# A change to a kernel

A Trainium2 kernel in raw Bass for eight cores. Each change is traced through the code before it is run; then its result is given, and at the end why.

## The inputs

From the reference program:

~~~python
D_MODEL = 1024
BATCH = 8
SEQ = 2048
DEPTH = 2
DEC_BATCH = 128
DEC_SEQ = 4
PAST_LEN = 16384
PAGE_SIZE = 128
EXPAND = 2
E_A = EXPAND * D_MODEL
HEAD_K = 128
N_HEADS_A = E_A // HEAD_K
HEAD_V = E_A // N_HEADS_A
CHUNK_A = 64
E_B = EXPAND * D_MODEL
CHUNK_B = 128
GROUP_B = 128
N_GROUPS_B = E_B // GROUP_B
N_A_LAYERS = (DEPTH + 1) // 2
N_B_LAYERS = DEPTH // 2
ALPHA = (2 * DEPTH) ** 0.25
BETA = (8 * DEPTH) ** -0.25
LN_EPS = 1e-5
kernel_name = "hgrn2_chunk_gmlp_hybrid_step"
def setup_inputs(seed: int = 0) -> dict:
    key = jax.random.key(seed)
    ks = jax.random.split(key, 16)
    nrm = jax.random.normal
    f32 = jnp.float32
    return {
        "x_prompt": nrm(ks[0], (BATCH, SEQ, D_MODEL), f32),
        "x_sample": nrm(ks[1], (DEC_BATCH, DEC_SEQ, D_MODEL), f32),
        "state_hgrn": 0.5 * nrm(ks[2], (N_A_LAYERS, DEC_BATCH, N_HEADS_A, HEAD_K, HEAD_V), f32),
        "w_in_a": nrm(ks[3], (N_A_LAYERS, D_MODEL, 4 * E_A), f32) * D_MODEL ** -0.5,
        "lb_logits_a": 0.1 * nrm(ks[4], (N_A_LAYERS + 1, N_HEADS_A * HEAD_K), f32),
        "gnorm_a": 1.0 + 0.02 * nrm(ks[5], (N_A_LAYERS, E_A), f32),
        "w_out_a": nrm(ks[6], (N_A_LAYERS, E_A, D_MODEL), f32) * (E_A ** -0.5 * BETA),
        "w_in_b": nrm(ks[7], (N_B_LAYERS, D_MODEL, 3 * E_B), f32) * D_MODEL ** -0.5,
        "lnv_g_b": 1.0 + 0.02 * nrm(ks[8], (N_B_LAYERS, E_B), f32),
        "lnv_b_b": 0.02 * nrm(ks[9], (N_B_LAYERS, E_B), f32),
        "w_s_b": nrm(ks[10], (N_B_LAYERS, N_GROUPS_B, CHUNK_B, CHUNK_B), f32) * CHUNK_B ** -0.5,
        "b_s_b": 1.0 + 0.02 * nrm(ks[11], (N_B_LAYERS, N_GROUPS_B, CHUNK_B), f32),
        "w_out_b": nrm(ks[12], (N_B_LAYERS, E_B, D_MODEL), f32) * (E_B ** -0.5 * BETA),
        "ln_g": 1.0 + 0.02 * nrm(ks[13], (DEPTH, D_MODEL), f32),
        "ln_b": 0.02 * nrm(ks[14], (DEPTH, D_MODEL), f32),
    }
~~~

## The kernel

This version passes the check below. Parts that the changes do not touch are left out, as marked.

~~~python
import math
from contextlib import ExitStack
import numpy as np
import concourse.bass as bass
import concourse.mybir as mybir
from concourse.bass_utils import run_bass_kernel_spmd
F32 = mybir.dt.float32
BF16 = mybir.dt.bfloat16
AF = mybir.ActivationFunctionType
ALU = mybir.AluOpType
NCORES = 8
D = 1024
SEQ = 2048
NS = 16
NSTOK = 64
H = 16
ALPHA = 4.0 ** 0.25
EPS = 1e-5
SETS = {"tanh": ("silu", "gelu", "exp"), "silu": ("silu",), "gelu": ("gelu",), "ln": ("nle",), "exp": ("nle", "exp")}
ENGINES = ("pe", "act", "dve", "pool", "sp")
class Buf:
    def __init__(self, name, ap, space=None, lo=0, hi=0):
# ... lines 23 to 37 left out
    def __getitem__(self, k):
        return self.ap[k]
class Bank:
    def __init__(self, ps, front):
        self.ps = ps
        self.front = front
        self.lw = None
        self.rd = []
        self.peers = [self]
        self.bank = None
        self.left = 0
        self.ops = []
    def v(self, n=512, p=128, j=0, p0=0):
        return self.ps[p0:p0 + p, self.bank * 512 + j:self.bank * 512 + j + n]
class Op:
# ... lines 53 to 58 left out
        self.dma = dma
# ... lines 60 to 64 left out
        self.port = False
# ... lines 66 to 70 left out
class Plan:
    EPOCH = 3000
    RESERVE = 3
    SLACK = 0.25
    LAT = 0.05
    TABLE = 1.28
    DMALAT = 2.0
    DMABW = 200.0e3
    def __init__(self, nc, es):
        self.nc = nc
        self.es = es
        self.ops = []
        self.nsem = 0
        self.eng = {"pe": nc.tensor, "act": nc.scalar, "dve": nc.vector, "pool": nc.gpsimd, "sp": nc.sync}
        self.order = []
    def newsem(self, tag):
        self.nsem += 1
        return self.es.enter_context(self.nc.semaphore("s%s%d" % (tag, self.nsem)))
    def rec(self, e, fns, reads, writes, cost, fset=None, dma=False, port=False):
        op = Op(len(self.ops), e, fns, cost, fset, dma)
        op.port = port or (e == "pool" and not dma)
# ... lines 92 to 119 left out
        return op
    def dma(self, q, out, in_, sbuf, load, nbytes, is_out=False, early=0, after=None):
        op = self.rec(q, [lambda eng: eng.dma_start(out=out, in_=in_)], () if load else (sbuf,),
                      (sbuf,) if load else (), 0.6 if q == "pool" else 0.15, None, True)
        op.nbytes = nbytes
        op.sbuf = sbuf
        op.is_out = is_out
        op.prio -= early
        if after is not None:
            op.deps.add(after)
        if sbuf.lastdma is not None:
            op.deps.add(sbuf.lastdma)
        sbuf.lastdma = op.i
        return op
# ... lines 134 to 213 left out
    def emit(self):
# ... lines 215 to 269 left out
        for sval, sem in fin.values():
            self.eng["sp"].wait_ge(sem, sval)
def c_act(n):
    return 0.17 + 0.00084 * n
def c_dve(n):
    return 0.14 + 0.00107 * n
def c_pool(n):
    return 0.1 + 0.0023 * n
def c_mm(n):
    return max(0.045, 0.004 + n * 0.00045)
def MM(out, lhsT, rhs, start, stop):
    return lambda t: t.matmul(out(), lhsT=lhsT, rhs=rhs, start=start, stop=stop, skip_group_check=True)
def build_nc():
    nc = bass.Bass("TRN2", target_bir_lowering=False)
    def din(name, shape):
        return nc.dram_tensor(name, list(shape), F32, kind="ExternalInput").ap()
    def dout(name, shape):
        return nc.dram_tensor(name, list(shape), F32, kind="ExternalOutput").ap()
# ... lines 288 to 293 left out
    wv = din("wv", [128, 8 * 2048])
# ... lines 295 to 297 left out
    bs = din("bs", [1, 16 * 128])
    bss = din("bss", [1, 16 * 64])
# ... lines 300 to 303 left out
    lvbc = din("lvbc", [1, 2048])
# ... lines 305 to 311 left out
    with ExitStack() as es:
        S = Plan(nc, es)
        def raw(name, shape, dt):
            return es.enter_context(nc.sbuf_tensor(name, list(shape), dt))
        def sb(name, shape, dt):
            return Buf(name, raw(name, shape, dt))
        def P(fn, reads, writes, cost):
            return S.op("pool", fn, reads, writes, cost)
        def V(fn, reads, writes, cost, port=False):
            return S.rec("dve", [fn], reads, writes, cost, port=port)
        def A(fn, reads, writes, cost, fset=None):
            return S.op("act", fn, reads, writes, cost, fset)
        def T(fns, reads, writes, cost):
            return S.rec("pe", fns, reads, writes, cost)
        S.op = lambda e, fn, reads, writes, cost, fset=None: S.rec(e, [fn], reads, writes, cost, fset)
        PS = es.enter_context(nc.psum_tensor("PS", [128, 4096], F32))
        def bank(front=False):
            return Bank(PS, front)
        xt_raw = raw("XT", [128, 8, 1024], BF16)
        XT = [Buf("XT%d" % i, xt_raw[:, :, i * 128:(i + 1) * 128]) for i in range(8)]
        XTS = sb("XTS", [128, 8, 64], BF16)
        ot_raw = raw("OT", [128, 16, 1024], BF16)
        OT = [[Buf("OT%d_%d" % (g, i), None) for i in range(8)] for g in range(16)]
        ots_raw = raw("OTS", [128, 16, 64], BF16)
        OTS = [Buf("OTS%d" % g, None) for g in range(16)]
        wh_raw = raw("WH", [128, 4, 2048], BF16)
        WH = [Buf("WH%d" % k, wh_raw[:, k, :]) for k in range(4)]
        wb_raw = raw("WBIG", [128, 8, 2048], BF16)
        WBIG = [Buf("WB%d" % k, wb_raw[:, k, :]) for k in range(8)]
        sc_raw = raw("SC", [128, 16, 128], F32)
        SC = [Buf("SC%d" % h, sc_raw[:, h, :]) for h in range(H)]
        identF = sb("identF", [128, 128], F32)
        identB = sb("identB", [128, 128], BF16)
        onesB = sb("onesB", [128, 128], BF16)
        maskU = sb("maskU", [128, 128], F32)
        maskS = sb("maskS", [64, 64], F32)
        rowsel = sb("rowsel", [64, 16], BF16)
        scm = sb("scm", [128, 65], F32)
        rmS = sb("rmS", [128, 64], F32)
        lbc = sb("lbc", [128, 5 * 16 + 8], F32)
        gnc = sb("gnc", [128, 16], F32)
        WST = sb("WST", [128, 16 * 128], BF16)
        WSM = sb("WSM", [64, 16 * 64], BF16)
        LNG = sb("LNG", [128, 1024], F32)
        LNB = sb("LNB", [128, 1024], F32)
        GB = sb("GB", [128, 2048], BF16)
        RR = sb("RR", [128, 1024], BF16)
        RRS = sb("RRS", [128, 512], BF16)
        LL = sb("LL", [128, 1024], BF16)
        SCO = [sb("SCO%d" % i, [128, 4, 128], BF16) for i in range(2)]
        ARN = 18720
        arena = raw("ARENA", [128, ARN], F32)
        space = []
        class Carver:
            def __init__(self, off=0):
                self.off = off
            def get(self, name, shape, dt):
                n = int(np.prod(shape[1:]))
                words = n if dt is F32 else (n + 1) // 2
                lo = self.off
                self.off += words
                assert self.off <= ARN, (name, self.off)
                ap = arena[:, lo:lo + words]
                if dt is BF16:
                    ap = ap.bitcast(BF16)
                if len(shape) == 3:
                    ap = ap.rearrange("p (a b) -> p a b", b=shape[2])
                return Buf(name, ap, space, lo, lo + words)
        c0v = Carver(0)
        S0 = [[c0v.get("S0_%d%d" % (k, hf), [128, 1024], F32) for hf in range(2)] for k in range(2)]
        F = {}
        def f32(nm, k):
            F[nm, k] = c0v.get("%s%d" % (nm, k), [128, 512], F32)
        def b16(nm, k):
            F[nm, k] = c0v.get("%s%d" % (nm, k), [128, 512], BF16)
# ... lines 387 to 389 left out
        VM = c0v.get("VM", [128, 2048], BF16)
# ... lines 391 to 402 left out
        for k in range(2):
# ... lines 404 to 406 left out
            b16("Tb", k)
            F["Pst", k] = c0v.get("Pst%d" % k, [128, 5, 128], F32)
        for k in range(3):
            F["gin", k] = c0v.get("gin%d" % k, [128, 8], F32)
            F["G", k] = c0v.get("G%d" % k, [128, 8], F32)
        SF = {}
        for k in range(1):
            for nm in ("tg", "lf", "C", "rs"):
                SF[nm, k] = c0v.get("s%s%d" % (nm, k), [128, 64], F32)
            for nm in ("A", "B", "Sc", "osq"):
                SF[nm, k] = c0v.get("s%s%d" % (nm, k), [128, 64], BF16)
            for nm in ("V", "Ke"):
                SF[nm, k] = c0v.get("s%s%d" % (nm, k), [128, 128], BF16)
            SF["G", k] = c0v.get("sG%d" % k, [128, 16], F32)
        c1v = Carver(0)
        VG = [c1v.get("VG%d" % k, [128, 2048], F32) for k in range(2)]
        off = c1v.off
        NG = [c1v.get("NG%d" % k, [128, 2048], BF16) for k in range(2)]
        XIN = [c1v.get("XIN%d" % k, [128, 1024], F32) for k in range(2)]
        X1 = [c1v.get("X1_%d" % k, [128, 1024], F32) for k in range(9)]
        STT = [c1v.get("st%d" % k, [128, 40], F32) for k in range(4)]
        c2v = Carver(off)
        TT = [[c2v.get("T%d_%d" % (k, j), [128, 512], F32) for j in range(2)] for k in range(4)]
        c3v = Carver(off + 2048)
        GBF = [[c3v.get("gb%d_%d" % (k, j), [128, 512], F32) for j in range(2)] for k in range(2)]
        XST = [S0[0][0], S0[0][1], S0[1][0], S0[1][1]]
        P(lambda g: g.memset(identF[:], 0.0), (), (identF,), 0.3)
        P(lambda g: g.affine_select(out=identF[:], in_=identF[:], pattern=[[-1, 128]], compare_op=ALU.not_equal,
                                    fill=1.0, base=0, channel_multiplier=1), (identF,), (identF,), 0.5)
        P(lambda g: g.tensor_copy(out=identB[:], in_=identF[:]), (identF,), (identB,), 0.3)
        P(lambda g: g.memset(onesB[:], 1.0), (), (onesB,), 0.3)
        P(lambda g: g.memset(maskU[:], 1.0), (), (maskU,), 0.3)
        P(lambda g: g.affine_select(out=maskU[:], in_=maskU[:], pattern=[[1, 128]], compare_op=ALU.is_ge,
                                    fill=0.0, base=0, channel_multiplier=-1), (maskU,), (maskU,), 0.5)
        P(lambda g: g.memset(maskS[:], 1.0), (), (maskS,), 0.3)
        mS3 = maskS[:].rearrange("p (a b) -> p a b", b=4)
        P(lambda g: g.affine_select(out=mS3, in_=mS3, pattern=[[4, 16], [1, 4]], compare_op=ALU.is_ge,
                                    fill=0.0, base=0, channel_multiplier=-1), (maskS,), (maskS,), 0.5)
        P(lambda g: g.affine_select(out=mS3, in_=mS3, pattern=[[-4, 16], [0, 4]], compare_op=ALU.is_ge,
                                    fill=0.0, base=0, channel_multiplier=1), (maskS,), (maskS,), 0.5)
        P(lambda g: g.memset(rowsel[:], 1.0), (), (rowsel,), 0.3)
        P(lambda g: g.affine_select(out=rowsel[:], in_=rowsel[:], pattern=[[-4, 16]], compare_op=ALU.is_ge,
# ... lines 449 to 459 left out
        S.dma("sp", gnc[:], gnm[:, :], gnc, True, 8192)
        V(lambda v: v.tensor_tensor(out=lbc[:, 32:48], in0=lbc[:, 0:16], in1=lbc[:, 16:32], op=ALU.subtract), (lbc,), (lbc,), 0.2)
        A(lambda a: a.activation(out=lbc[:, 32:48], in_=lbc[:, 32:48], func=AF.Tanh, scale=0.5), (lbc,), (lbc,), 0.2, "tanh")
        V(lambda v: v.tensor_scalar(out=lbc[:, 0:16], in0=lbc[:, 32:48], scalar1=0.25, scalar2=0.75, op0=ALU.mult, op1=ALU.add), (lbc,), (lbc,), 0.2)
        V(lambda v: v.tensor_scalar(out=lbc[:, 16:32], in0=lbc[:, 32:48], scalar1=-0.25, scalar2=0.25, op0=ALU.mult, op1=ALU.add), (lbc,), (lbc,), 0.2)
        V(lambda v: v.tensor_scalar(out=lbc[:, 48:64], in0=lbc[:, 32:48], scalar1=0.25, scalar2=-0.25, op0=ALU.mult, op1=ALU.add), (lbc,), (lbc,), 0.2)
        V(lambda v: v.memset(lbc[:, 80:81], EPS), (lbc,), (lbc,), 0.1)
        A(lambda a: a.activation(out=lbc[:, 64:80], in_=lbc[:, 16:32], func=AF.Ln), (lbc,), (lbc,), 0.2, "ln")
        epsc = lbc[:, 80:81]
        def lnload(l):
            S.dma("sp", LNG[:], lng[l, 0, :].partition_broadcast(128), LNG, True, 524288)
            S.dma("sp", LNB[:], lnb[l, 0, :].partition_broadcast(128), LNB, True, 524288)
        def x_tile(j, row0, stg):
            rows = 128 if j < 8 else 64
            src = xp[row0:row0 + rows, :] if j < 8 else xs[0:rows, :]
            S.dma("sp", stg[0:rows, 0:1024], src, stg, True, rows * 4096, early=400)
            transposes(j, stg, 0)
        def transposes(j, stg, which):
            rows = 128 if j < 8 else 64
            for half in range(2):
                b = bank(True)
                T([lambda t, kc=half * 4 + q, q=q, b=b: t.transpose(b.v(rows, 128, q * 128), stg[0:rows, kc * 128:(kc + 1) * 128],
                                                                   identF[0:rows, 0:rows]) for q in range(4)],
                  (stg, identF), (b,), 0.48)
                xb = XT[j] if j < 8 else XTS
                dst = xb[:, half * 4:half * 4 + 4, :]
                if half == 0:
                    A(lambda a, b=b, dst=dst: a.activation(out=dst, in_=b.v().rearrange("p (a b) -> p a b", b=128)[:, :, 0:rows], func=AF.Copy),
                      (b,), (xb,), c_act(rows * 4))
                else:
                    V(lambda v, b=b, dst=dst: v.tensor_copy(out=dst, in_=b.v().rearrange("p (a b) -> p a b", b=128)[:, :, 0:rows]),
                      (b,), (xb,), c_dve(rows * 4))
        def wia_load(h):
            for hf in range(2):
                w = WH[(h % 2) * 2 + hf]
                S.dma("pool", w[:].rearrange("p (a b) -> p a b", b=512), wia[h, :, hf * 2048:(hf + 1) * 2048].rearrange("p (a b) -> p a b", b=512),
                      w, True, 1 << 20, early=300)
        def wuz_load(g):
            w = WH[g % 4]
            S.dma("pool", w[:].rearrange("p (a b) -> p a b", b=512), wuz[g].rearrange("p (a b) -> p a b", b=512), w, True, 1 << 20, early=200)
        def wbig_load(src, k, early=0, after=None):
            w = WBIG[k]
            S.dma("pool", w[:].rearrange("p (a b) -> p a b", b=512), src[:, k * 2048:(k + 1) * 2048].rearrange("p (a b) -> p a b", b=512),
                  w, True, 1 << 20, early=early, after=after)
        def l0_front(h, N, xt, xbufs, f, samp):
            Wk = [WH[(h % 2) * 2], WH[(h % 2) * 2 + 1]]
            W3 = wh_raw[:, (h % 2) * 2:(h % 2) * 2 + 2, :].rearrange("p a (k c) -> p (a k) c", c=512)
            c0 = lbc[:, h:h + 1]
            nc1 = lbc[:, 48 + h:49 + h]
            def proj(sl):
                b = bank(True)
                T([MM(lambda b=b: b.v(N), W3[:, kc, sl * 128:(sl + 1) * 128], xt[:, kc, :], kc == 0, kc == 7) for kc in range(8)],
                  (*Wk, *xbufs), (b,), 8 * c_mm(N))
                return b
            tg, lf = f["tg"], f["lf"]
            tz = proj(1)
            A(lambda a: a.activation(out=tz.v(N), in_=tz.v(N), func=AF.Tanh, scale=-0.5), (tz,), (tz,), c_act(N), "tanh")
            tq = proj(0)
            A(lambda a: a.activation(out=tq.v(N), in_=tq.v(N), func=AF.Silu), (tq,), (tq,), c_act(N), "silu")
            b = proj(3)
            A(lambda a, b=b: a.activation(out=tg[:, 0:N], in_=b.v(N), func=AF.Silu), (b,), (tg,), c_act(N), "silu")
            A(lambda a: a.activation(out=lf[:, 0:N], in_=tz.v(N), func=AF.Ln, scale=nc1, bias=c0), (tz, lbc), (lf,), c_act(N) + 0.2, "ln")
            ntile = 1 if samp else 4
            rows = 64 if samp else 128
            b = bank(True)
            T([MM(lambda b=b, ti=ti: b.v(128, rows, ti * 128), xt[:, kc, ti * 128:ti * 128 + rows], W3[:, kc, 256:384],
                  ti == 0 and kc == 0, kc == 7) for ti in range(ntile) for kc in range(8)],
              (*Wk, *xbufs), (b,), ntile * 8 * c_mm(128))
            Vt = f["V"]
            V(lambda v, b=b: v.tensor_copy(out=Vt[0:rows, 0:ntile * 128], in_=b.v(ntile * 128, rows)), (b,), (Vt,), c_dve(ntile * 128))
            return tz, tq
        def l0_prompt(u, sbi, h, bi):
            N = 512
# ... lines 533 to 599 left out
        def l0_out(h, N, f, bo, otb, ot):
            osq, rs, tg = f["osq"], f["rs"], f["tg"]
            A(lambda a: a.activation(out=osq[:, 0:N], in_=bo.v(N), func=AF.Square), (bo,), (osq,), c_act(N))
            b = bank()
            T([MM(lambda: b.v(N), onesB[:], osq[:, 0:N], True, True)], (onesB, osq), (b,), c_mm(N))
            A(lambda a: a.activation(out=rs[:, 0:N], in_=b.v(N), func=AF.Ln, scale=1.0 / 128.0, bias=epsc), (b, lbc), (rs,), c_act(N), "ln")
            A(lambda a: a.activation(out=rs[:, 0:N], in_=rs[:, 0:N], func=AF.Exp, scale=-0.5), (rs,), (rs,), c_act(N), "exp")
            V(lambda v: v.scalar_tensor_tensor(out=rs[:, 0:N], in0=bo.v(N), scalar=gnc[:, h:h + 1], in1=rs[:, 0:N], op0=ALU.mult, op1=ALU.mult),
              (bo, gnc, rs), (rs,), c_dve(N))
            P(lambda e: e.tensor_tensor(out=ot, in0=rs[:, 0:N], in1=tg[:, 0:N], op=ALU.mult), (rs, tg), otb, c_pool(N))
        def l0_sample(h):
            N = 64
# ... lines 612 to 637 left out
            for hf in range(2):
                X = S0[k][hf]
# ... lines 640 to 643 left out
            for hf in range(2):
                X = S0[k][hf]
# ... lines 646 to 651 left out
                P(lambda e, hf=hf, X=X: e.tensor_tensor(out=X[:].rearrange("p (i v) -> p i v", v=128), in0=X[:].rearrange("p (i v) -> p i v", v=128),
                                                        in1=G[:, hf * 8:hf * 8 + 8].rearrange("p (i o) -> p i o", o=1).to_broadcast([128, 8, 128]),
                                                        op=ALU.mult), (X, G), (X,), 1.9)
                S.dma("sp", sso[h, :, hf * 1024:(hf + 1) * 1024], X[:], X, False, 1 << 19, is_out=True)
            l0_out(h, N, f, bo, (OTS[h],), ots_raw[:, h, :])
        def tile_info(ti):
            if ti < 8:
                return 128, ti * 128
            return 64, 0
        def ot_src(ti, e):
            if ti < 8:
                return ot_raw[:, e, ti * 128:(ti + 1) * 128], OT[e][ti]
            return ots_raw[:, e, :], OTS[e]
        cnt = [0]
        def ln_stats(ti, pieces, src, rows, st):
            for c, ap in enumerate(pieces):
                V(lambda v, c=c, ap=ap: v.bn_stats(out=st[0:rows, c * 6:(c + 1) * 6], in_=ap), (src,), (st,), 0.69)
            n = len(pieces)
            V(lambda v: v.bn_aggr(out=st[0:rows, 24:26], in_=st[0:rows, 0:n * 6]), (st,), (st,), 0.23)
            A(lambda a: a.activation(out=st[0:rows, 26:27], in_=st[0:rows, 25:26], func=AF.Ln, scale=1.0, bias=epsc[0:rows, :]), (st, lbc), (st,), 0.25, "ln")
            A(lambda a: a.activation(out=st[0:rows, 26:27], in_=st[0:rows, 26:27], func=AF.Exp, scale=-0.5), (st,), (st,), 0.22, "exp")
        def outproj_ln(ti, resid, dst):
            rows, _ = tile_info(ti)
            st = STT[cnt[0] % 4]
            cnt[0] += 1
            srcs = [ot_src(ti, e) for e in range(16)]
            for nh in range(2):
                b = bank(True)
                T([MM(lambda b=b: b.v(512, rows), srcs[e][0], wb_raw[:, e // 2, (e % 2) * 1024 + nh * 512:(e % 2) * 1024 + nh * 512 + 512],
                      e == 0, e == 15) for e in range(16)], (*[s[1] for s in srcs], *WBIG), (b,), 16 * c_mm(512))
                V(lambda v, b=b, nh=nh: v.scalar_tensor_tensor(out=dst[0:rows, nh * 512:(nh + 1) * 512], in0=resid[0:rows, nh * 512:(nh + 1) * 512],
                                                               scalar=ALPHA, in1=b.v(512, rows), op0=ALU.mult, op1=ALU.add),
                  (resid, b), (dst,), c_dve(512))
            ln_stats(ti, [dst[0:rows, nh * 512:(nh + 1) * 512] for nh in range(2)], dst, rows, st)
            V(lambda v: v.scalar_tensor_tensor(out=dst[0:rows, 0:1024], in0=dst[0:rows, 0:1024], scalar=st[0:rows, 24:25], in1=LNG[0:rows, :],
                                               op0=ALU.subtract, op1=ALU.mult), (dst, st, LNG), (dst,), c_dve(1024), port=True)
            V(lambda v: v.scalar_tensor_tensor(out=dst[0:rows, 0:1024], in0=dst[0:rows, 0:1024], scalar=st[0:rows, 26:27], in1=LNB[0:rows, :],
                                               op0=ALU.mult, op1=ALU.add), (dst, st, LNB), (dst,), c_dve(1024), port=True)
        itz = [0]
        def uz(g, blk, second):
            W = WH[g % 4]
            Wg = W[:].rearrange("p (k c) -> p k c", c=256)
            samp = blk == 2
            N = 64 if samp else 512
            xt = XTS[:] if samp else xt_raw[:, :, blk * 512:(blk + 1) * 512]
            xb = (XTS,) if samp else XT[blk * 4:blk * 4 + 4]
            T2, T3 = TT[itz[0] % 4]
            itz[0] += 1
# ... lines 700 to 713 left out
            else:
                P(lambda e: e.tensor_tensor(out=T2[:, 0:N], in0=T2[:, 0:N], in1=T3[:, 0:N], op=ALU.mult), (T2, T3), (T2,), c_pool(N))
                V(lambda e: e.tensor_tensor(out=ot, in0=ot, in1=T2[:, 0:N], op=ALU.mult), (*ob, T2), ob, c_dve(N), port=True)
        vcnt = [0]
        def v_tile(ti):
            rows, c0_ = tile_info(ti)
            k = vcnt[0] % 2
            vcnt[0] += 1
            vg, ng = VG[k], NG[k]
            st = STT[cnt[0] % 4]
            cnt[0] += 1
            xt = XTS[:] if ti == 8 else xt_raw[:, :, c0_:c0_ + 128]
            xb = XTS if ti == 8 else XT[ti]
            for nb in range(4):
                b = bank(True)
                T([MM(lambda b=b: b.v(512, rows), xt[:, kc, :], wb_raw[:, kc, nb * 512:(nb + 1) * 512], kc == 0, kc == 7) for kc in range(8)],
                  (xb, *WBIG), (b,), 8 * c_mm(512))
                A(lambda a, b=b, nb=nb: a.activation(out=vg[0:rows, nb * 512:(nb + 1) * 512], in_=b.v(512, rows), func=AF.Gelu_apprx_tanh),
                  (b,), (vg,), c_act(512), "gelu")
            ln_stats(ti, [vg[0:rows, nb * 512:(nb + 1) * 512] for nb in range(4)], vg, rows, st)
            V(lambda v: v.scalar_tensor_tensor(out=st[0:rows, 27:28], in0=st[0:rows, 24:25], scalar=-1.0, in1=st[0:rows, 26:27],
                                               op0=ALU.mult, op1=ALU.mult), (st,), (st,), 0.12)
            A(lambda a: a.activation(out=vg[0:rows, :], in_=vg[0:rows, :], func=AF.Identity, scale=st[0:rows, 26:27], bias=st[0:rows, 27:28]),
              (vg, st), (vg,), 1.9)
            P(lambda e: e.tensor_tensor(out=ng[0:rows, :], in0=vg[0:rows, :], in1=GB[0:rows, :], op=ALU.mult), (vg, GB), (ng,), 4.0)
            if ti == 8:
                for nb in range(4):
                    GF, BF = GBF[nb % 2]
                    S.dma("sp", GF[0:64, :], lvg[0, nb * 512:(nb + 1) * 512].partition_broadcast(64), GF, True, 131072)
                    S.dma("sp", BF[0:64, :], lvb[0, nb * 512:(nb + 1) * 512].partition_broadcast(64), BF, True, 131072)
                    P(lambda e, nb=nb, GF=GF: e.tensor_tensor(out=GF[0:64, :], in0=vg[0:64, nb * 512:(nb + 1) * 512], in1=GF[0:64, :], op=ALU.mult),
                      (vg, GF), (GF,), c_pool(512))
                    P(lambda e, GF=GF, BF=BF: e.tensor_tensor(out=GF[0:64, :], in0=GF[0:64, :], in1=BF[0:64, :], op=ALU.add), (GF, BF), (GF,), c_pool(512))
                    S.dma("sp", cvo[:, nb * 512:(nb + 1) * 512], GF[0:64, :], GF, False, 131072, is_out=True)
            tw = rows
            gpb = 512 // tw
            Ws, Rs = (WST, RR) if ti < 8 else (WSM, RRS)
            for j in range(16 // gpb):
                b = bank()
                gs = range(j * gpb, (j + 1) * gpb)
                T([MM(lambda b=b, g=g: b.v(tw, 128, (g % gpb) * tw), ng[0:rows, g * 128:(g + 1) * 128], Ws[0:rows, g * tw:(g + 1) * tw], g % gpb == 0, False)
                   for g in gs] +
                  [MM(lambda b=b, g=g: b.v(tw, 128, (g % gpb) * tw), LL[(g // 8) * 64:(g // 8) * 64 + 2, (g % 8) * 128:(g % 8 + 1) * 128],
                      Rs[(g // 8) * 64:(g // 8) * 64 + 2, (g % 8) * tw:(g % 8 + 1) * tw], False, True) for g in gs],
                  (ng, Ws, LL, Rs), (b,), 2 * gpb * c_mm(tw))
                src = lambda b=b: b.v().rearrange("p (a b) -> p a b", b=tw)
                if ti < 8:
                    ot = ot_raw[:, j * gpb:(j + 1) * gpb, c0_:c0_ + 128]
                    ob = [OT[g][ti] for g in gs]
                else:
                    ot = ots_raw[:, j * gpb:(j + 1) * gpb, :]
                    ob = [OTS[g] for g in gs]
                if j * gpb < 8:
                    V(lambda v, ot=ot, src=src: v.tensor_tensor(out=ot, in0=ot, in1=src(), op=ALU.mult), (*ob, b), ob, c_dve(512))
                else:
                    A(lambda a, ot=ot, src=src: a.activation(out=ot, in_=src(), func=AF.Copy), (b,), ob, c_act(512))
        for sbi in range(2):
            if sbi == 0:
                x_tile(0, 0, XST[0])
                wia_load(0)
                for j in range(1, 4):
# ... lines 775 to 784 left out
            for h in range(H):
# ... lines 786 to 791 left out
                if sbi == 1:
                    S.dma("sp", spo[h], SC[h][:], SC[h], False, 65536, is_out=True)
                if h // 8 == sbi:
                    l0_sample(h)
                if h + 2 < H:
                    wia_load(h + 2)
                if 1 <= h < 9:
                    wbig_load(woa, h - 1, after=mark)
                if sbi == 0 and h == 2:
                    S.dma("pool", WST[:].rearrange("p (a b) -> p a b", b=512), wst[:, :].rearrange("p (a b) -> p a b", b=512), WST, True, 1 << 20, after=mark)
                    S.dma("pool", WSM[:].rearrange("p (a b) -> p a b", b=512), wsm[:, :].rearrange("p (a b) -> p a b", b=512), WSM, True, 1 << 18, after=mark)
                    S.dma("pool", GB[:].rearrange("p (a b) -> p a b", b=512), lvg[0, :].partition_broadcast(128).rearrange("p (a b) -> p a b", b=512), GB, True, 1 << 20, after=mark)
                    P(lambda e: e.memset(LL[0:66, :], 1.0), (), (LL,), 1.0)
                    for hf in range(2):
                        S.dma("pool", RR[hf * 64 + 1:hf * 64 + 2, :], bs[0:1, hf * 1024:(hf + 1) * 1024], RR, True, 4096)
                        S.dma("pool", RRS[hf * 64 + 1:hf * 64 + 2, :], bss[0:1, hf * 512:(hf + 1) * 512], RRS, True, 2048)
                        S.dma("pool", LL[hf * 64:hf * 64 + 1, :], lvbc[0:1, hf * 1024:(hf + 1) * 1024], LL, True, 4096)
                    lnload(0)
                if sbi == 0 and h == 4:
                    W3_ = WST[:].rearrange("p (g t) -> p g t", t=128)
                    Wm3 = WSM[:].rearrange("p (g t) -> p g t", t=64)
                    for g in range(16):
                        P(lambda e, g=g: e.tensor_tensor(out=W3_[:, g, :], in0=W3_[:, g, :], in1=maskU[:], op=ALU.mult), (WST, maskU), (WST,), 0.35)
                        P(lambda e, g=g: e.tensor_tensor(out=Wm3[:, g, :], in0=Wm3[:, g, :], in1=maskS[:], op=ALU.mult), (WSM, maskS), (WSM,), 0.25)
                    V(lambda e: e.tensor_scalar(out=GB[:], in0=GB[:], scalar1=0.5, scalar2=None, op0=ALU.mult), (GB,), (GB,), 1.2)
                    V(lambda e: e.tensor_scalar(out=LL[0:66, :], in0=LL[0:66, :], scalar1=0.5, scalar2=None, op0=ALU.mult), (LL,), (LL,), 1.2)
                    for j in range(4):
                        b = bank()
                        T([MM(lambda b=b: b.v(), onesB[:], WST[:, j * 512:(j + 1) * 512], True, True)], (onesB, WST), (b,), 0.25)
                        r = (j // 2) * 64
                        A(lambda a, b=b, r=r, j=j: a.activation(out=RR[r:r + 1, (j % 2) * 512:(j % 2 + 1) * 512], in_=b.v(512, 1, 0, r), func=AF.Copy),
                          (b,), (RR,), 0.5)
                    for j in range(2):
                        b = bank()
                        T([MM(lambda b=b: b.v(), onesB[0:64, :], WSM[:, j * 512:(j + 1) * 512], True, True)], (onesB, WSM), (b,), 0.25)
                        A(lambda a, b=b, r=j * 64: a.activation(out=RRS[r:r + 1, :], in_=b.v(512, 1, 0, r), func=AF.Copy), (b,), (RRS,), 0.5)
            tiles = list(range(8)) if sbi == 0 else [0, 1, 2, 3, 8, 4, 5, 6, 7]
            for g in range(4):
                wuz_load(g)
            for n, ti in enumerate(tiles):
                rows, _ = tile_info(ti)
                xin = XIN[n % 2]
                src = xp[sbi * 1024 + ti * 128:sbi * 1024 + ti * 128 + rows, :] if ti < 8 else xs[0:rows, :]
                S.dma("sp", xin[0:rows, :], src, xin, True, rows * 4096, early=100)
                outproj_ln(ti, xin, X1[ti])
                transposes(ti, X1[ti], 1)
            lnload(1)
            for k in range(8):
                wbig_load(wv, k)
            blks = (0, 1) if sbi == 0 else (0, 2, 1)
            for g in range(8):
                for blk in blks:
                    uz(g, blk, False)
                wuz_load(g + 4)
            for ti in tiles:
# ... lines 847 to 869 left out
LAST = []
_NC_CACHE = {}
def kernel(x_prompt, x_sample, state_hgrn, w_in_a, lb_logits_a, gnorm_a, w_out_a, w_in_b, lnv_g_b, lnv_b_b,
# ... lines 873 to 879 left out
    wv = c(wb[:, 2048:4096].reshape(8, 128, 2048).transpose(1, 0, 2).reshape(128, 8 * 2048))
# ... lines 881 to 884 left out
    wsm = c(np.tile(w4[None, :, :, None, :], (16, 1, 1, 16, 1)).reshape(64, 16 * 64))
    bsr = np.asarray(b_s_b, f)[0]
    bs = c(bsr.reshape(1, 16 * 128))
# ... lines 888 to 891 left out
    bss = c(np.tile(bsr[:, 0:4], (1, 16)).reshape(1, 16 * 64))
# ... lines 893 to 896 left out
    st = np.asarray(state_hgrn, f)[0].reshape(NCORES, NS, H, 128, 128)
# ... lines 898 to 916 left out
~~~

## The check

Each version is built for the chip and then run in the instruction-level simulator with its race detector on. The run must end, and the outputs must be finite and agree with the reference within bounds. A version can fail by a data race, a semaphore race, a deadlock, NaN or inf, wrong values, a read of memory that it has not written, or a refusal by the build. The simulator fills memory that was never written with NaN and refuses most reads of bytes that still belong to an earlier tile. The race detector takes semaphore waits and drains, with what follows from them, as order. Queue order serves between TensorE's matmuls and transposes, except in the row-tile case below; on another engine it does not order a compute instruction's write after an earlier compute instruction's read, whatever the distance. It also counts as data races, when nothing orders them, two engines on one PSUM bank and 32-partition quadrant, reads included; two matmuls from different row tiles of one tiling mode into one bank and quadrant; and two Pool instructions in which different Q7 cores both read or both write the same 16 partitions, the cores being counted from each operand's start partition. A wait on an engine's compute instruction covers its earlier compute instructions. Most reads of SBUF or PSUM bytes last written under another tensor's name are refused, padding included.

## Change 1, to the kernel above

~~~diff
--- before.py
+++ after.py
@@ -357,7 +357,8 @@
         GB = sb("GB", [128, 2048], BF16)
         RR = sb("RR", [128, 1024], BF16)
         RRS = sb("RRS", [128, 512], BF16)
-        LL = sb("LL", [128, 1024], BF16)
+        LL = sb("LL", [128, 256], BF16)
+        LLS = sb("LLS", [128, 128], BF16)
         SCO = [sb("SCO%d" % i, [128, 4, 128], BF16) for i in range(2)]
         ARN = 18720
         arena = raw("ARENA", [128, ARN], F32)
@@ -419,9 +420,9 @@
                 SF[nm, k] = c0v.get("s%s%d" % (nm, k), [128, 128], BF16)
             SF["G", k] = c0v.get("sG%d" % k, [128, 16], F32)
         c1v = Carver(0)
-        VG = [c1v.get("VG%d" % k, [128, 2048], F32) for k in range(2)]
+        VG = [[c1v.get("VG%d_%d" % (k, j), [128, 512], F32) for j in range(4)] for k in range(2)]
         off = c1v.off
-        NG = [c1v.get("NG%d" % k, [128, 2048], BF16) for k in range(2)]
+        NG = [[c1v.get("NG%d_%d" % (k, j), [128, 512], BF16) for j in range(4)] for k in range(2)]
         XIN = [c1v.get("XIN%d" % k, [128, 1024], F32) for k in range(2)]
         X1 = [c1v.get("X1_%d" % k, [128, 1024], F32) for k in range(9)]
         STT = [c1v.get("st%d" % k, [128, 40], F32) for k in range(4)]
@@ -429,7 +430,9 @@
         TT = [[c2v.get("T%d_%d" % (k, j), [128, 512], F32) for j in range(2)] for k in range(4)]
         c3v = Carver(off + 2048)
         GBF = [[c3v.get("gb%d_%d" % (k, j), [128, 512], F32) for j in range(2)] for k in range(2)]
-        XST = [S0[0][0], S0[0][1], S0[1][0], S0[1][1]]
+        X1B = [c1v.get("X1B%d" % k, [128, 1024], BF16) for k in range(2)]
+        c4v = Carver(0)
+        XST = [c4v.get("XST%d" % k, [128, 1024], BF16) for k in range(4)]
         P(lambda g: g.memset(identF[:], 0.0), (), (identF,), 0.3)
         P(lambda g: g.affine_select(out=identF[:], in_=identF[:], pattern=[[-1, 128]], compare_op=ALU.not_equal,
                                     fill=1.0, base=0, channel_multiplier=1), (identF,), (identF,), 0.5)
@@ -472,23 +475,19 @@
         def x_tile(j, row0, stg):
             rows = 128 if j < 8 else 64
             src = xp[row0:row0 + rows, :] if j < 8 else xs[0:rows, :]
-            S.dma("sp", stg[0:rows, 0:1024], src, stg, True, rows * 4096, early=400)
+            S.dma("pool", stg[0:rows, :].rearrange("p (a b) -> p a b", b=512), src.rearrange("p (a b) -> p a b", b=512), stg, True, rows * 4096, early=400)
             transposes(j, stg, 0)
         def transposes(j, stg, which):
             rows = 128 if j < 8 else 64
-            for half in range(2):
-                b = bank(True)
-                T([lambda t, kc=half * 4 + q, q=q, b=b: t.transpose(b.v(rows, 128, q * 128), stg[0:rows, kc * 128:(kc + 1) * 128],
-                                                                   identF[0:rows, 0:rows]) for q in range(4)],
-                  (stg, identF), (b,), 0.48)
-                xb = XT[j] if j < 8 else XTS
-                dst = xb[:, half * 4:half * 4 + 4, :]
-                if half == 0:
-                    A(lambda a, b=b, dst=dst: a.activation(out=dst, in_=b.v().rearrange("p (a b) -> p a b", b=128)[:, :, 0:rows], func=AF.Copy),
-                      (b,), (xb,), c_act(rows * 4))
-                else:
-                    V(lambda v, b=b, dst=dst: v.tensor_copy(out=dst, in_=b.v().rearrange("p (a b) -> p a b", b=128)[:, :, 0:rows]),
-                      (b,), (xb,), c_dve(rows * 4))
+            b = bank(True)
+            bb = lambda: b.v().bitcast(BF16)
+            T([lambda t, kc=kc: t.transpose(bb()[:, kc * 128:kc * 128 + rows], stg[0:rows, kc * 128:(kc + 1) * 128], identB[0:rows, 0:rows])
+               for kc in range(8)], (stg, identB), (b,), 0.48)
+            xb = XT[j] if j < 8 else XTS
+            A(lambda a: a.activation(out=xb[:, 0:4, :], in_=bb()[:, 0:512].rearrange("p (a b) -> p a b", b=128)[:, :, 0:rows], func=AF.Copy),
+              (b,), (xb,), c_act(rows * 4))
+            V(lambda v: v.tensor_copy(out=xb[:, 4:8, :], in_=bb()[:, 512:1024].rearrange("p (a b) -> p a b", b=128)[:, :, 0:rows]),
+              (b,), (xb,), c_dve(rows * 4))
         def wia_load(h):
             for hf in range(2):
                 w = WH[(h % 2) * 2 + hf]
@@ -499,8 +498,11 @@
             S.dma("pool", w[:].rearrange("p (a b) -> p a b", b=512), wuz[g].rearrange("p (a b) -> p a b", b=512), w, True, 1 << 20, early=200)
         def wbig_load(src, k, early=0, after=None):
             w = WBIG[k]
-            S.dma("pool", w[:].rearrange("p (a b) -> p a b", b=512), src[:, k * 2048:(k + 1) * 2048].rearrange("p (a b) -> p a b", b=512),
-                  w, True, 1 << 20, early=early, after=after)
+            if src is wv:
+                part = src[:, :].rearrange("p (k c) -> p k c", c=2048)[:, (k % 2) * 4:(k % 2) * 4 + 4, (k // 2) * 512:(k // 2 + 1) * 512]
+            else:
+                part = src[:, :].rearrange("p (e f) -> p e f", f=1024)[:, (k % 4) * 4:(k % 4) * 4 + 4, (k // 4) * 512:(k // 4 + 1) * 512]
+            S.dma("pool", w[:].rearrange("p (a b) -> p a b", b=512), part, w, True, 1 << 20, early=early, after=after)
         def l0_front(h, N, xt, xbufs, f, samp):
             Wk = [WH[(h % 2) * 2], WH[(h % 2) * 2 + 1]]
             W3 = wh_raw[:, (h % 2) * 2:(h % 2) * 2 + 2, :].rearrange("p a (k c) -> p (a k) c", c=512)
@@ -664,8 +666,8 @@
             return ots_raw[:, e, :], OTS[e]
         cnt = [0]
         def ln_stats(ti, pieces, src, rows, st):
-            for c, ap in enumerate(pieces):
-                V(lambda v, c=c, ap=ap: v.bn_stats(out=st[0:rows, c * 6:(c + 1) * 6], in_=ap), (src,), (st,), 0.69)
+            for c, (pb, ap) in enumerate(pieces):
+                V(lambda v, c=c, ap=ap: v.bn_stats(out=st[0:rows, c * 6:(c + 1) * 6], in_=ap), (pb,), (st,), 0.69)
             n = len(pieces)
             V(lambda v: v.bn_aggr(out=st[0:rows, 24:26], in_=st[0:rows, 0:n * 6]), (st,), (st,), 0.23)
             A(lambda a: a.activation(out=st[0:rows, 26:27], in_=st[0:rows, 25:26], func=AF.Ln, scale=1.0, bias=epsc[0:rows, :]), (st, lbc), (st,), 0.25, "ln")
@@ -677,12 +679,12 @@
             srcs = [ot_src(ti, e) for e in range(16)]
             for nh in range(2):
                 b = bank(True)
-                T([MM(lambda b=b: b.v(512, rows), srcs[e][0], wb_raw[:, e // 2, (e % 2) * 1024 + nh * 512:(e % 2) * 1024 + nh * 512 + 512],
-                      e == 0, e == 15) for e in range(16)], (*[s[1] for s in srcs], *WBIG), (b,), 16 * c_mm(512))
+                T([MM(lambda b=b: b.v(512, rows), srcs[e][0], wb_raw[:, nh * 4 + e // 4, (e % 4) * 512:(e % 4) * 512 + 512],
+                      e == 0, e == 15) for e in range(16)], (*[s[1] for s in srcs], *WBIG[nh * 4:nh * 4 + 4]), (b,), 16 * c_mm(512))
                 V(lambda v, b=b, nh=nh: v.scalar_tensor_tensor(out=dst[0:rows, nh * 512:(nh + 1) * 512], in0=resid[0:rows, nh * 512:(nh + 1) * 512],
                                                                scalar=ALPHA, in1=b.v(512, rows), op0=ALU.mult, op1=ALU.add),
                   (resid, b), (dst,), c_dve(512))
-            ln_stats(ti, [dst[0:rows, nh * 512:(nh + 1) * 512] for nh in range(2)], dst, rows, st)
+            ln_stats(ti, [(dst, dst[0:rows, nh * 512:(nh + 1) * 512]) for nh in range(2)], dst, rows, st)
             V(lambda v: v.scalar_tensor_tensor(out=dst[0:rows, 0:1024], in0=dst[0:rows, 0:1024], scalar=st[0:rows, 24:25], in1=LNG[0:rows, :],
                                                op0=ALU.subtract, op1=ALU.mult), (dst, st, LNG), (dst,), c_dve(1024), port=True)
             V(lambda v: v.scalar_tensor_tensor(out=dst[0:rows, 0:1024], in0=dst[0:rows, 0:1024], scalar=st[0:rows, 26:27], in1=LNB[0:rows, :],
@@ -726,23 +728,23 @@
             xb = XTS if ti == 8 else XT[ti]
             for nb in range(4):
                 b = bank(True)
-                T([MM(lambda b=b: b.v(512, rows), xt[:, kc, :], wb_raw[:, kc, nb * 512:(nb + 1) * 512], kc == 0, kc == 7) for kc in range(8)],
-                  (xb, *WBIG), (b,), 8 * c_mm(512))
-                A(lambda a, b=b, nb=nb: a.activation(out=vg[0:rows, nb * 512:(nb + 1) * 512], in_=b.v(512, rows), func=AF.Gelu_apprx_tanh),
-                  (b,), (vg,), c_act(512), "gelu")
-            ln_stats(ti, [vg[0:rows, nb * 512:(nb + 1) * 512] for nb in range(4)], vg, rows, st)
-            V(lambda v: v.scalar_tensor_tensor(out=st[0:rows, 27:28], in0=st[0:rows, 24:25], scalar=-1.0, in1=st[0:rows, 26:27],
-                                               op0=ALU.mult, op1=ALU.mult), (st,), (st,), 0.12)
-            A(lambda a: a.activation(out=vg[0:rows, :], in_=vg[0:rows, :], func=AF.Identity, scale=st[0:rows, 26:27], bias=st[0:rows, 27:28]),
-              (vg, st), (vg,), 1.9)
-            P(lambda e: e.tensor_tensor(out=ng[0:rows, :], in0=vg[0:rows, :], in1=GB[0:rows, :], op=ALU.mult), (vg, GB), (ng,), 4.0)
+                T([MM(lambda b=b: b.v(512, rows), xt[:, kc, :], wb_raw[:, nb * 2 + kc // 4, (kc % 4) * 512:(kc % 4) * 512 + 512], kc == 0, kc == 7) for kc in range(8)],
+                  (xb, *WBIG[nb * 2:nb * 2 + 2]), (b,), 8 * c_mm(512))
+                A(lambda a, b=b, nb=nb: a.activation(out=vg[nb][0:rows, :], in_=b.v(512, rows), func=AF.Gelu_apprx_tanh),
+                  (b,), (vg[nb],), c_act(512), "gelu")
+            ln_stats(ti, [(vg[nb], vg[nb][0:rows, :]) for nb in range(4)], None, rows, st)
+            for nb in range(4):
+                V(lambda v, nb=nb: v.tensor_scalar(out=vg[nb][0:rows, :], in0=vg[nb][0:rows, :], scalar1=st[0:rows, 24:25], scalar2=st[0:rows, 26:27],
+                                                   op0=ALU.subtract, op1=ALU.mult), (vg[nb], st), (vg[nb],), 0.4, port=True)
+                P(lambda e, nb=nb: e.tensor_tensor(out=ng[nb][0:rows, :], in0=vg[nb][0:rows, :], in1=GB[0:rows, nb * 512:(nb + 1) * 512], op=ALU.mult),
+                  (vg[nb], GB), (ng[nb],), 1.05)
             if ti == 8:
                 for nb in range(4):
                     GF, BF = GBF[nb % 2]
                     S.dma("sp", GF[0:64, :], lvg[0, nb * 512:(nb + 1) * 512].partition_broadcast(64), GF, True, 131072)
                     S.dma("sp", BF[0:64, :], lvb[0, nb * 512:(nb + 1) * 512].partition_broadcast(64), BF, True, 131072)
-                    P(lambda e, nb=nb, GF=GF: e.tensor_tensor(out=GF[0:64, :], in0=vg[0:64, nb * 512:(nb + 1) * 512], in1=GF[0:64, :], op=ALU.mult),
-                      (vg, GF), (GF,), c_pool(512))
+                    P(lambda e, nb=nb, GF=GF: e.tensor_tensor(out=GF[0:64, :], in0=vg[nb][0:64, :], in1=GF[0:64, :], op=ALU.mult),
+                      (vg[nb], GF), (GF,), c_pool(512))
                     P(lambda e, GF=GF, BF=BF: e.tensor_tensor(out=GF[0:64, :], in0=GF[0:64, :], in1=BF[0:64, :], op=ALU.add), (GF, BF), (GF,), c_pool(512))
                     S.dma("sp", cvo[:, nb * 512:(nb + 1) * 512], GF[0:64, :], GF, False, 131072, is_out=True)
             tw = rows
@@ -751,11 +753,15 @@
             for j in range(16 // gpb):
                 b = bank()
                 gs = range(j * gpb, (j + 1) * gpb)
-                T([MM(lambda b=b, g=g: b.v(tw, 128, (g % gpb) * tw), ng[0:rows, g * 128:(g + 1) * 128], Ws[0:rows, g * tw:(g + 1) * tw], g % gpb == 0, False)
+                if ti < 8:
+                    p0 = (j // 2) * 64
+                    Ls, Rj = LL[p0:p0 + 5, (j % 2) * 128:(j % 2 + 1) * 128], RR[p0:p0 + 5, (j % 2) * 512:(j % 2 + 1) * 512]
+                else:
+                    Ls, Rj = LLS[j * 64:j * 64 + 9, :], RRS[j * 64:j * 64 + 9, :]
+                T([MM(lambda b=b, g=g: b.v(tw, 128, (g % gpb) * tw), ng[g // 4][0:rows, (g % 4) * 128:(g % 4 + 1) * 128], Ws[0:rows, g * tw:(g + 1) * tw], g % gpb == 0, False)
                    for g in gs] +
-                  [MM(lambda b=b, g=g: b.v(tw, 128, (g % gpb) * tw), LL[(g // 8) * 64:(g // 8) * 64 + 2, (g % 8) * 128:(g % 8 + 1) * 128],
-                      Rs[(g // 8) * 64:(g // 8) * 64 + 2, (g % 8) * tw:(g % 8 + 1) * tw], False, True) for g in gs],
-                  (ng, Ws, LL, Rs), (b,), 2 * gpb * c_mm(tw))
+                  [MM(lambda b=b: b.v(), Ls, Rj, False, True)],
+                  (*[ng[q] for q in sorted({g // 4 for g in gs})], Ws, LL, LLS, Rs), (b,), gpb * c_mm(tw) + c_mm(512))
                 src = lambda b=b: b.v().rearrange("p (a b) -> p a b", b=tw)
                 if ti < 8:
                     ot = ot_raw[:, j * gpb:(j + 1) * gpb, c0_:c0_ + 128]
@@ -801,12 +807,20 @@
                     S.dma("pool", WST[:].rearrange("p (a b) -> p a b", b=512), wst[:, :].rearrange("p (a b) -> p a b", b=512), WST, True, 1 << 20, after=mark)
                     S.dma("pool", WSM[:].rearrange("p (a b) -> p a b", b=512), wsm[:, :].rearrange("p (a b) -> p a b", b=512), WSM, True, 1 << 18, after=mark)
                     S.dma("pool", GB[:].rearrange("p (a b) -> p a b", b=512), lvg[0, :].partition_broadcast(128).rearrange("p (a b) -> p a b", b=512), GB, True, 1 << 20, after=mark)
-                    P(lambda e: e.memset(LL[0:66, :], 1.0), (), (LL,), 1.0)
-                    for hf in range(2):
-                        S.dma("pool", RR[hf * 64 + 1:hf * 64 + 2, :], bs[0:1, hf * 1024:(hf + 1) * 1024], RR, True, 4096)
-                        S.dma("pool", RRS[hf * 64 + 1:hf * 64 + 2, :], bss[0:1, hf * 512:(hf + 1) * 512], RRS, True, 2048)
-                        S.dma("pool", LL[hf * 64:hf * 64 + 1, :], lvbc[0:1, hf * 1024:(hf + 1) * 1024], LL, True, 4096)
-                    lnload(0)
+                    P(lambda e: e.memset(LL[0:69, :], 1.0), (), (LL,), 0.4)
+                    P(lambda e: e.memset(LLS[0:73, :], 1.0), (), (LLS,), 0.4)
+                    for j in range(4):
+                        S.dma("pool", LL[(j // 2) * 64:(j // 2) * 64 + 4, (j % 2) * 128:(j % 2 + 1) * 128],
+                              lvbc[0, j * 512:(j + 1) * 512].rearrange("(a b) -> a b", b=128), LL, True, 2048)
+                    for j in range(2):
+                        S.dma("pool", LLS[j * 64:j * 64 + 8, :], lvbc[0, j * 1024:(j + 1) * 1024].rearrange("(a b) -> a b", b=128), LLS, True, 4096)
+                    P(lambda e: e.memset(LNG[0:73, :], 0.0), (), (LNG,), 1.0)
+                    for p0 in (0, 64):
+                        for c_, r, w in ((0, 5, 128), (512, 9, 64)):
+                            nb_ = 512 // w
+                            m3 = LNG[p0:p0 + r, c_:c_ + 512].rearrange("p (a b) -> p a b", b=w)
+                            P(lambda e, m3=m3, nb_=nb_, w=w: e.affine_select(out=m3, in_=m3, pattern=[[-1, nb_], [0, w]], compare_op=ALU.not_equal,
+                                                                           fill=1.0, base=0, channel_multiplier=1), (LNG,), (LNG,), 0.6)
                 if sbi == 0 and h == 4:
                     W3_ = WST[:].rearrange("p (g t) -> p g t", t=128)
                     Wm3 = WSM[:].rearrange("p (g t) -> p g t", t=64)
@@ -814,17 +828,25 @@
                         P(lambda e, g=g: e.tensor_tensor(out=W3_[:, g, :], in0=W3_[:, g, :], in1=maskU[:], op=ALU.mult), (WST, maskU), (WST,), 0.35)
                         P(lambda e, g=g: e.tensor_tensor(out=Wm3[:, g, :], in0=Wm3[:, g, :], in1=maskS[:], op=ALU.mult), (WSM, maskS), (WSM,), 0.25)
                     V(lambda e: e.tensor_scalar(out=GB[:], in0=GB[:], scalar1=0.5, scalar2=None, op0=ALU.mult), (GB,), (GB,), 1.2)
-                    V(lambda e: e.tensor_scalar(out=LL[0:66, :], in0=LL[0:66, :], scalar1=0.5, scalar2=None, op0=ALU.mult), (LL,), (LL,), 1.2)
+                    V(lambda e: e.tensor_scalar(out=LL[0:69, :], in0=LL[0:69, :], scalar1=0.5, scalar2=None, op0=ALU.mult), (LL,), (LL,), 0.3)
+                    V(lambda e: e.tensor_scalar(out=LLS[0:73, :], in0=LLS[0:73, :], scalar1=0.5, scalar2=None, op0=ALU.mult), (LLS,), (LLS,), 0.3)
                     for j in range(4):
                         b = bank()
                         T([MM(lambda b=b: b.v(), onesB[:], WST[:, j * 512:(j + 1) * 512], True, True)], (onesB, WST), (b,), 0.25)
                         r = (j // 2) * 64
-                        A(lambda a, b=b, r=r, j=j: a.activation(out=RR[r:r + 1, (j % 2) * 512:(j % 2 + 1) * 512], in_=b.v(512, 1, 0, r), func=AF.Copy),
-                          (b,), (RR,), 0.5)
+                        V(lambda v, b=b, r=r, j=j: v.tensor_tensor(out=RR[r:r + 5, (j % 2) * 512:(j % 2 + 1) * 512], in0=b.v(512, 5, 0, r),
+                                                                   in1=LNG[r:r + 5, 0:512], op=ALU.mult), (b, LNG), (RR,), 0.7)
                     for j in range(2):
                         b = bank()
                         T([MM(lambda b=b: b.v(), onesB[0:64, :], WSM[:, j * 512:(j + 1) * 512], True, True)], (onesB, WSM), (b,), 0.25)
-                        A(lambda a, b=b, r=j * 64: a.activation(out=RRS[r:r + 1, :], in_=b.v(512, 1, 0, r), func=AF.Copy), (b,), (RRS,), 0.5)
+                        V(lambda v, b=b, r=j * 64: v.tensor_tensor(out=RRS[r:r + 9, :], in0=b.v(512, 9, 0, r), in1=LNG[r:r + 9, 512:1024], op=ALU.mult),
+                          (b, LNG), (RRS,), 0.7)
+                    for j in range(4):
+                        r = (j // 2) * 64 + 4
+                        S.dma("pool", RR[r:r + 1, (j % 2) * 512:(j % 2 + 1) * 512], bs[0:1, j * 512:(j + 1) * 512], RR, True, 2048)
+                    for j in range(2):
+                        S.dma("pool", RRS[j * 64 + 8:j * 64 + 9, :], bss[0:1, j * 512:(j + 1) * 512], RRS, True, 2048)
+                    lnload(0)
             tiles = list(range(8)) if sbi == 0 else [0, 1, 2, 3, 8, 4, 5, 6, 7]
             for g in range(4):
                 wuz_load(g)
@@ -834,7 +856,9 @@
                 src = xp[sbi * 1024 + ti * 128:sbi * 1024 + ti * 128 + rows, :] if ti < 8 else xs[0:rows, :]
                 S.dma("sp", xin[0:rows, :], src, xin, True, rows * 4096, early=100)
                 outproj_ln(ti, xin, X1[ti])
-                transposes(ti, X1[ti], 1)
+                xbt = X1B[n % 2]
+                A(lambda a, ti=ti, rows=rows, xbt=xbt: a.activation(out=xbt[0:rows, :], in_=X1[ti][0:rows, :], func=AF.Copy), (X1[ti],), (xbt,), c_act(1024))
+                transposes(ti, xbt, 1)
             lnload(1)
             for k in range(8):
                 wbig_load(wv, k)
~~~

### Trace

1. The hunks, in order.
- a. `LL` shrinks to [128,256]; new `LLS` [128,128] bf16.
- b. `VG` and `NG` become four Bufs of 512 columns per slot.
- c. New `X1B` (two bf16 [128,1024], from `c1v`); `XST` becomes four bf16 Bufs from `c4v = Carver(0)`.
- d. `x_tile` loads by a casting Pool DMA; `transposes` puts eight bf16 transposes in one bank, which ScalarE and VectorE both read.
- e. `wbig_load` gets new layouts for `wv` and for other sources.
- f. `ln_stats` takes (Buf, AP) pairs.
- g. `outproj_ln` uses new weight indices and reads four `WBIG`.
- h. `v_tile`: new weight indices, per-piece normalisation on VectorE.
- i. One bias matmul per bank, contraction 5 or 9.
- j. h == 2: memsets and DMAs into `LL`, `LLS`; block masks built in `LNG`; `lnload(0)` removed.
- k. h == 4: `RR`, `RRS` written by VectorE, then DMAs of `bs`, `bss`; `lnload(0)` moved here.
- l. ScalarE copies `X1[ti]` to `X1B`, which is transposed.

2. Arena space (b, c). In words: VG 2×4×512 = 4096 = `off`. NG 2×4×256 = 2048 gives 6144. XIN 2048 gives 8192, X1 9216 gives 17408, STT 160 gives 17568, X1B 2×512 gives 18592. `ARN` is 18720, so 512 bytes remain and the assert holds. XST takes words 0 to 2048. SBUF shrinks: `LL` 2048 bytes becomes 512 + 256. No refusal for space.

3. Aliasing (c). XST overlaps `S0[0]` and `VG[0]`, now under separate names. All come from `Carver.get`, which passes `space, lo, lo + words` to `Buf`. The overlap handling in `Buf.__init__` and `rec` is left out. Each XST is written whole over `0:rows` by its own DMA before the transposes read `0:rows`. The underlying tensor is the one `arena`.

4. The DMA in `x_tile` casts fp32 to bf16. The Trainium skill, DMA: Bandwidth & Descriptors, allows a cast only on a DMA issued from GpSimd, and the queue is `"pool"`. Shapes are [rows,2,512] on both sides. Legal.

5. Transposes (d). The bank viewed as bf16 has 1024 columns. kc = 0 writes 0:rows, kc = 7 writes 896:896+rows, ending at 1024 for rows = 128. The Trainium skill, PSUM — Partial Sum Buffer, says a transpose writes its input dtype, and 2-byte elements land correctly in unit-step, even-length, word-aligned runs. Runs of 128 or 64 starting at byte 256·kc meet that. For rows = 64 the readers slice `[:, :, 0:rows]` and touch only written columns.

6. Do ScalarE and VectorE read one bank together? Before, each half had its own `bank(True)` and one reader. Now `A(... (b,), (xb,))` and `V(... (b,), (xb,))` share `b` on all 128 partitions, and two reads of one bank and quadrant count as a race. Both ops name `xb` as written, so a write-after-write edge on the Buf puts the VectorE copy behind the ScalarE copy. `Buf` and `Bank` carry last-writer state (`lw`), but the lines of `rec` that turn it into a wait are left out. The printed declaration gives the edge; nothing printed removes it.

7. Weight layouts (e, g, h). For `wv`, slot k holds kc = (k%2)·4..+4 of column block k//2. The reader takes slot `nb*2 + kc//4`, column `(kc%4)*512`. nb = 0, kc = 5: slot 1, block 0, kc 4+1. nb = 3, kc = 7: slot 7, block 3, kc 4+3. It matches. For the output weights, slot k holds e = (k%4)·4..+4 of half k//4; the reader takes `nh*4 + e//4`. nh = 1, e = 15: slot 7, half 1, e 12+3. The old reader had e at flat column e·1024, which agrees with `f=1024`. The declared reads `WBIG[nh*4:nh*4+4]` and `WBIG[nb*2:nb*2+2]` cover the slots used. The later load of the second output weight is in lines left out.

8. Normalisation (f, h). (x − mean)·rstd equals the removed x·rstd − mean·rstd. Both pointer scalars are fp32 from `st`, declared read, start partition 0. `bn_stats` reads `pb`, the piece ScalarE wrote. The Pool product reads `vg[nb]` after the VectorE write through the declared Buf. `ng[g // 4]` at column `(g % 4)*128` is old column g·128.

9. Bias values (i, j, k). For bank j, rows p0..p0+3 of `LL` hold 0.5·lvbc of groups 4j..4j+3, and row p0+4 keeps 0.5 from the memset. j = 3: p0 = 64, columns 128:256, `lvbc[1536:2048]`. `RR` rows r..r+3 hold the column sums times the mask, and row r+4 is first written as sum×0 and then overwritten by the `bs` DMA, declared on `RR`. The product gives 0.5·lvbc·colsum for the column's own group plus 0.5·bs, as before. `bss` has 16×64 columns; half j is j·512, the old index. `LLS` rows j·64..+8 hold groups 8j..8j+7, row 8 the 0.5. Reads end at rows 68 and 72, inside the memsets `0:69` and `0:73`.

10. The masks in `LNG`. `identF` shows the rule: fill 1.0 where channel − index is 0. With `pattern=[[-1, nb_], [0, w]]` the fill lands where the channel equals the block number. For p0 = 0 this is the block diagonal, and row 4 (or 8) stays 0. For p0 = 64 the question is whether the channel counts from the operand's first partition. If it counted from partition 0, 64 − a would never be 0, the mask would be zero and groups 8 to 15 would lose lvbc·colsum, a term of about 0.5×0.02×1 per element. The Trainium skill does not say which holds. The check's text counts cores from each operand's start partition, which fits a relative count.

11. Pool ordering (j). The memset of `LNG[0:73]` and the selects at partition 64 put different Q7 cores on partitions 64 to 79. Every one of these ops declares `LNG` as written, so each depends on the one before. Whether `emit` turns a same-engine edge into a wait is left out. `lnload(0)` writes `LNG` after the VectorE reads that declare it, and comes before `outproj_ln`.

12. Row tiles (i). The group matmuls use 128 rows (64 for ti == 8); the bias matmul uses 5 or 9 rows at partition 0 or 64, into the same bank. The rule names different row tiles of one tiling mode. Each bank now has a single small-contraction matmul, and the others are of a larger tile size. The old sample bank j = 1 already paired 64 rows at partition 0 with rows at 64. Accumulation: `start` is set only for `g % gpb == 0`; later groups overwrite cleared columns, setting the bits, and the 512-wide matmul adds on all of them.

13. Hunk l. `xbt[0:rows]` is written by ScalarE and read by the transposes over the same rows. `X1` stays fp32 for the residual. `XT` was already bf16, so the rounding is unchanged.

14. Weighing. No fault is certain from the printed lines. The riskiest new access is the pair of reads of one bank in `transposes`, closed by `(b,), (xb,)` on both ops. Next come the channel origin at partition 64, which would give wrong values, and the Pool edges on `LNG`. The forecast is a pass.

Verdict before the run: it passes the check (chance of passing: 66 in 100).

### Result

The version failed with a data race.

~~~text
RaceCondition: Serialization hazard (Pool instruction with Q7 core 0 reading SBUF partitions 64-79 then Pool instruction with Q7 core 4 reading SBUF partitions 64-79): the earlier instruction is Pool instruction #37 and engine Pool is only synchronized with Pool instructions through #36 when the current instruction issues; two Q7 cores both reading, or both writing, the same 16 SBUF partitions at the same time can corrupt data and hang the Pool engine (seen on trn2 hardware). Make the Pool engine wait for the earlier instruction's completion before it issues the current one.
Earlier instruction:
I-124 :  PL TensorScalarAffineSelect wait:S[spool15]>=20 out=[dt.float32@LNG_set+66048:[[1024, 9], [1, 512]]] in=[R[Pool_val_1065353216_125], dt.float32@LNG_set+66048:[[1024, 9], [1, 512]]] base=0 pattern=[[-1, 8], [0, 64]] channel_multiplier=1 compare_op=AluOpType.not_equal fill_value=nan  update:S[spool15]++1
Current instruction:
I-318 :  PL TensorTensor wait:S[sdve1]>=21 out=[dt.float32@ARENA_set+16920:[[18720, 128], [1, 4]]] in=[dt.float32@ARENA_set+4609:[[18720, 128], [129, 4]], dt.float32@ARENA_set+4608:[[18720, 128], [129, 4]]] op=AluOpType.subtract  update:S[spool15]++1
~~~

## Trying a fix

Earlier instruction I-124, Pool #37, is the last `affine_select` of the mask loop: offset 66048 is 64·1024 + 512, with 9 rows and 512 columns, so `p0 = 64`, `c_ = 512`. Q7 cores count from the operand's start partition, so core 0 reads partitions 64-79. Current instruction I-318 subtracts on 128 partitions of `ARENA` from partition 0; there core 4 reads 64-79. I-318 shares no Buf with `LNG` and waits only for `sdve1>=21`; `spool15>=20` is I-124's wait. Pool is synchronized through #36. Step 11 weighed only ops on `LNG`. The slip is the slice `LNG[p0:p0 + r, ...]`. Every Pool operand must start at partition 0, with `base=-p0` moving the diagonal; that also cures the other `p0 = 64` select. A wait would guard just one neighbour. No other printed Pool compute starts elsewhere.

~~~diff
--- before.py
+++ after.py
@@ -817,9 +817,9 @@
                     P(lambda e: e.memset(LNG[0:73, :], 0.0), (), (LNG,), 1.0)
                     for p0 in (0, 64):
-                        for c_, r, w in ((0, 5, 128), (512, 9, 64)):
+                        for c_, w in ((0, 128), (512, 64)):
                             nb_ = 512 // w
-                            m3 = LNG[p0:p0 + r, c_:c_ + 512].rearrange("p (a b) -> p a b", b=w)
-                            P(lambda e, m3=m3, nb_=nb_, w=w: e.affine_select(out=m3, in_=m3, pattern=[[-1, nb_], [0, w]], compare_op=ALU.not_equal,
-                                                                           fill=1.0, base=0, channel_multiplier=1), (LNG,), (LNG,), 0.6)
+                            m3 = LNG[0:73, c_:c_ + 512].rearrange("p (a b) -> p a b", b=w)
+                            P(lambda e, m3=m3, nb_=nb_, w=w, p0=p0: e.affine_select(out=m3, in_=m3, pattern=[[-1, nb_], [0, w]], compare_op=ALU.not_equal,
+                                                                           fill=1.0, base=-p0, channel_multiplier=1), (LNG,), (LNG,), 0.6)
                 if sbi == 0 and h == 4:
                     W3_ = WST[:].rearrange("p (g t) -> p g t", t=128)
~~~

All four selects now cover partitions 0 to 72 from partition 0, so each core stays on the partitions it has in other Pool instructions. The memset covers `0:73`. Channel p minus 64 minus block is zero only in rows 64 to 67, or 64 to 71, so rows 4, 8, 68 and 72 stay 0. No space is added. The remaining risk is a fault hidden behind this race, such as the shared bank in `transposes`; a pass is likely. Chance of passing: 82 in 100.

The patched version passed the check.

The run confirms that the race is gone and that, with the masks built with `base=-p0`, the outputs agree with the reference within the check's bounds in the simulator; the patched version was not run on a chip. The patch cures the fault, adds no wait and keeps the change whole.

"A wait would guard just one neighbour" and "must start at partition 0" are too strong: a Pool wait before the next instruction also holds every later one. "That also cures the other `p0 = 64` select" is wrong too: that select comes before I-124 in the chain on `LNG`, and Pool was synchronized through #36, so the message reports no race on it.

## Why change 1 failed

The deciding rule comes from the check and the message: cores count from each operand's start partition, and two different cores that both read, or both write, one group of 16 partitions clash, whatever the tensor, unless Pool waits for the earlier instruction before it issues the later one.

In the original kernel every printed Pool compute instruction starts at partition 0, `memset(LL[0:66, :], 1.0)` included, so in those instructions core k always had the same partitions.

The message says that such a pair can corrupt data and hang the Pool engine, as seen on trn2 hardware.

The trace in hindsight. Step 11 saw the mechanism and tested too few pairs: "Every one of these ops declares `LNG` as written, so each depends on the one before." That holds for the pairs it looked at. The step assumed that only instructions sharing `LNG` could clash.

The printed code showed the gap. After the last select, `LNG` is next used by VectorE and `lnload(0)` at h == 4. Pool work in between, such as the 128-partition product ending `l0_out`, declares no `LNG` edge. The source line of I-318 itself is among the lines left out; the message prints its operands, all in `ARENA`. Step 14 then ranked the Pool edges on `LNG` last of its three risks, and its forecast of a pass was wrong.

Step 10 used the core-counting rule only for the channel origin. No run settles that question, and the patched version avoids it by starting at partition 0. The shared-bank reads of step 6 are unchanged in the patched version, so the simulator found them ordered. The arena sum of 18592 words recounts correctly.

To carry over. When a change adds a Pool compute instruction whose operand starts above partition 0, check it against every Pool instruction from which no wait separates it, on any tensor and for reads too. A dependency chain on its own buffer does not by itself order it before later Pool instructions outside that chain.
